# A change to a kernel

A Trainium2 kernel in Tile. Each change is traced through the code before it is run; then its result is given, and at the end why.

## The inputs

From the reference program:

~~~python
D_MODEL = 1024
BATCH = 1
SEQ = 256
DEPTH = 4
N_MIXERS = 3
N_A = (DEPTH + 2) // N_MIXERS
N_B = (DEPTH + 1) // N_MIXERS
N_C = DEPTH // N_MIXERS
DA_HEADS = 8
DA_HEAD_DIM = 64
DA_QK = 2 * DA_HEADS * DA_HEAD_DIM
DA_V = DA_HEADS * 2 * DA_HEAD_DIM
HG_EXPAND = 128
HG_HEADS = D_MODEL // HG_EXPAND
HG_KDIM = HG_EXPAND
HG_VDIM = D_MODEL // HG_HEADS
HG_FDIM = HG_HEADS * HG_KDIM
HG_CHUNK = 64
SW_Q_HEADS = 16
SW_KV_HEADS = 2
SW_HEAD_DIM = 64
SW_GROUP = SW_Q_HEADS // SW_KV_HEADS
SW_WINDOW = 128
SW_IN = SW_Q_HEADS * SW_HEAD_DIM + 2 * SW_KV_HEADS * SW_HEAD_DIM
N_BUCKETS = 32
MAX_DISTANCE = 128
N_BIAS_HEADS = 16
BLOCK = 128
D_FF = 4 * D_MODEL
PLE_DIM = 256
ALPHA = (2 * DEPTH) ** 0.25
BETA = (8 * DEPTH) ** -0.25
LN_EPS = 1e-5
RMS_EPS = 1e-6
kernel_name = "hybrid_diffattn_hgrn2_swa_sink_trunk"
_drawn_inputs = setup_inputs
def setup_inputs(seed: int = 0) -> dict:
    key = jax.random.key(seed)
    ks = jax.random.split(key, 24)
    f32 = jnp.float32
    D = D_MODEL
    def nrm(k, shape, scale):
        return jax.random.normal(k, shape, f32) * scale
    return {
        "x": nrm(ks[0], (BATCH, SEQ, D), 1.0),
        "p": nrm(ks[1], (DEPTH, BATCH, SEQ, PLE_DIM), 1.0),
        "rel_bias": nrm(ks[2], (N_BUCKETS, N_BIAS_HEADS), 0.5),
        "hg_lower_bound": nrm(ks[3], (DEPTH, HG_FDIM), 0.1),
        "da_w_in": nrm(ks[4], (N_A, D, 2 * DA_QK + DA_V), D ** -0.5),
        "da_lambda": nrm(ks[5], (N_A, 4, DA_HEAD_DIM), 0.1),
        "da_subln": 1.0 + nrm(ks[6], (N_A, 2 * DA_HEAD_DIM), 0.02),
        "da_w_out": nrm(ks[7], (N_A, DA_V, D), DA_V ** -0.5 * BETA),
        "hg_w_in": nrm(ks[8], (N_B, D, 2 * HG_FDIM + 2 * D), D ** -0.5),
        "hg_gnorm": 1.0 + nrm(ks[9], (N_B, HG_VDIM), 0.02),
        "hg_w_out": nrm(ks[10], (N_B, D, D), D ** -0.5 * BETA),
        "sw_w_in": nrm(ks[11], (N_C, D, SW_IN), D ** -0.5),
        "sw_sinks": nrm(ks[12], (N_C, SW_Q_HEADS), 0.5),
        "sw_w_out": nrm(ks[13], (N_C, SW_Q_HEADS * SW_HEAD_DIM, D), (SW_Q_HEADS * SW_HEAD_DIM) ** -0.5 * BETA),
        "ln_g": 1.0 + nrm(ks[14], (DEPTH, 2, D), 0.02),
        "ln_b": nrm(ks[15], (DEPTH, 2, D), 0.02),
        "w_up": nrm(ks[16], (DEPTH, D, D_FF), D ** -0.5),
        "w_down": nrm(ks[17], (DEPTH, D_FF, D), D_FF ** -0.5 * BETA),
        "w_ple": nrm(ks[18], (DEPTH, PLE_DIM, D), PLE_DIM ** -0.5 * 0.5),
        "w_ple_gate": nrm(ks[19], (DEPTH, D, D), D ** -0.5),
    }
def setup_inputs(seed=0):
    import zlib
    import numpy as np
    out = dict(_drawn_inputs(seed))
    spreads = {}
    factors = {'hg_lower_bound': 8.0, 'da_subln': 8.0, 'hg_gnorm': 21.524, 'sw_sinks': 8.0}
    for name, (base, spread) in spreads.items():
        noise = np.random.default_rng([zlib.crc32(name.encode()), seed]).standard_normal(out[name].shape)
        drawn = base * np.exp(spread * noise) if base else spread * noise
        out[name] = jnp.asarray(drawn.astype(out[name].dtype))
    for name, factor in factors.items():
        out[name] = (out[name] * factor).astype(out[name].dtype)
    return out
~~~

## The kernel

This version passes the check below. Parts that the changes do not touch are left out, as marked.

~~~python
import math
import numpy as np
import concourse.bass as bass
from concourse import mybir
from concourse.masks import make_identity
F32 = mybir.dt.float32
F32R = mybir.dt.float32r
BF16 = mybir.dt.bfloat16
U8 = mybir.dt.uint8
AF = mybir.ActivationFunctionType
ALU = mybir.AluOpType
PSUM = bass.MemoryType.PSUM
DRAM = bass.MemoryType.DRAM
P = 128
D = 1024
S = 256
KT = D // P
DEPTH = 4
ALPHA = (2 * DEPTH) ** 0.25
LN_EPS = 1e-5
RMS_EPS = 1e-6
NEG = -1.0e30
UL = 384
LEVELS = [1, 2, 4, 8, 16, 32, 64]
CH = 2048
HC = 1024
WBUF = 8
RBUF = 3
LS, LV, RV = 3, 2, 1
TAIL = 3
WARM = 10
NA = (2, 2, 3, 2)
def backward(ap):
    dims = [list(d) for d in ap.ap]
    step, n = dims[-1]
    dims[-1] = [-step, n]
    return bass.AP(ap.tensor, ap.offset + (n - 1) * step, dims)
class Weights:
    def __init__(self, tiles):
        self.tiles = tiles
    def sl(self, o, n):
        h, r = o // HC, o % HC
        return [t[h][:, r : r + n] for t in self.tiles]
class Tokens(list):
    def __init__(self, both):
        super().__init__([both[:, :, 0, :], both[:, :, 1, :]])
        self.both = both
class Trunk:
    def __init__(self, tc, ctx, ins, out):
# ... lines 50 to 59 left out
        self.cp = ec(tc.tile_pool(name="cp", bufs=1))
        self.wp = ec(tc.tile_pool(name="wp", bufs=1))
        self.hp = ec(tc.tile_pool(name="hp", bufs=1))
        self.sp = ec(tc.tile_pool(name="sp", bufs=4))
        self.ps = ec(tc.tile_pool(name="ps", bufs=4, space=PSUM))
        self.dr = ec(tc.tile_pool(name="dr", bufs=1, space=DRAM))
    def nm(self, s):
        self.n += 1
        return f"{s}_{self.n}"
    def mm_ps(self):
        return self.ps.tile([P, 512], F32, name=self.nm("mm"), tag="mm")
    def acc_ps(self):
        return self.ps.tile([P, 512], F32, name=self.nm("acc"), tag="acc")
    def push(self, gen):
        self.queue.append(gen)
        return gen
    def fill(self, us):
        while us > 0.05 and self.queue:
            try:
                us -= next(self.queue[0])
            except StopIteration:
                self.queue.pop(0)
    def fill_to(self, gen):
        while any(g is gen for g in self.queue):
            try:
                next(self.queue[0])
            except StopIteration:
                self.queue.pop(0)
    def fill_all(self):
        while self.queue:
            self.fill_to(self.queue[0])
    def split(self, hi, lo, src):
        return (
            self.nc.scalar.activation(hi, src, AF.Copy),
            self.nc.vector.tensor_tensor(lo, src, hi.bitcast(F32), op=ALU.subtract),
        )
    def mark(self, engine, r, lag):
        self.marks[engine].append((self.wpos + lag, r.ins.name))
    def behind(self, r, engine):
        for n, name in reversed(self.marks[engine]):
            if self.wpos > n:
                self.tc.add_manual_dep(
                    r.ins, name,
                    mybir.DependencyInfo(
                        mybir.DependencyClass.NoSync, mybir.DependencyReason.DATA
                    ),
                    reason="order",
                )
                break
    def raw(self, shape):
        return self.wp.tile(shape, F32, name=self.nm("wr"), tag="wr", bufs=RBUF)
    def preload(self, pieces=1):
        self.ahead.append(self.read_w(pieces))
    def load_w(self, pieces=1):
        return self.ahead.pop(0) if self.ahead else self.read_w(pieces)
    def read_w(self, pieces):
        nc = self.nc
# ... lines 117 to 122 left out
        tiles = [[], []]
        for o in range(0, CH, HC):
            for t, tag in zip(tiles, ("wh", "wl")):
                t.append(self.wp.tile([P, HC], F32R, name=self.nm(tag), tag=tag, bufs=WBUF))
            step = min(self.step, CH // pieces)
            for r in range(0, HC, step):
# ... lines 129 to 133 left out
                self.behind(b, "v")
        return Weights(tiles)
    def mm3(self, out, l, r, start, stop):
        mm = self.nc.tensor.matmul
        mm(out, l[0], r[0], start=start, stop=False)
        mm(out, l[0], r[1], start=False, stop=False)
        mm(out, l[1], r[0], start=False, stop=stop)
    def tokmm(self, out, hT, kts, blk, w, offs, start, stop, n=512):
        sl = slice(blk * P, blk * P + P)
        for i, kt in enumerate(kts):
            self.mm3(
                out, [x[:, kt, sl] for x in hT], w.sl(offs[i], n),
                start and i == 0, stop and i == len(kts) - 1,
            )
            yield 0.65 * n / 512
    def colmm(self, bank, hT, w, col, width):
        mm = self.nc.tensor.matmul
        ws = [w.sl(kt * width + col, P) for kt in range(KT)]
        for kt, (wh, _) in enumerate(ws):
            mm(bank, wh, hT.both[:, kt].rearrange("p a t -> p (a t)"), start=kt == 0, stop=False)
            yield 0.23
        for kt, (_, wl) in enumerate(ws):
            mm(bank[:, S:], wl, hT[0][:, kt, :], start=False, stop=kt == KT - 1)
            yield 0.12
    def join(self, out, bank, rev=False):
        x = self.wp.tile([P, S], F32, name=self.nm("cr"), tag="cr", bufs=2)
        self.nc.scalar.copy(x, bank[:, S:])
        views = [y.rearrange("p (b t) -> p b t", b=2) for y in (out, bank[:, :S], x)]
        if rev:
            views[1:] = [backward(y) for y in views[1:]]
        self.nc.vector.tensor_tensor(*views, op=ALU.add)
    def col2(self, hT, done):
        w = self.load_w()
        for c in range(2):
            ps = self.mm_ps()
            yield from self.colmm(ps, hT, w, c * P, 256)
            done(c, ps)
    def half(self, hT, evac, first=False):
        ws, ps = {}, {}
# ... lines 173 to 175 left out
        for blk, c in order:
            if c not in ws:
                ws[c] = self.load_w(4 if first else 1)
            if c == 0:
                ps[blk] = self.mm_ps()
# ... lines 181 to 186 left out
    def part(self, hT, w, c, blk, pieces):
        for ps, (o, n) in pieces:
            yield from self.tokmm(
                ps, hT, (2 * c, 2 * c + 1), blk, w, (o, 1024 + o), c == 0, c == 3, n=n
            )
    def new_hT(self):
        t = self.hp.tile([P, KT, 2, S], F32R, name=self.nm("hT"), tag="hT", bufs=2)
        return Tokens(t)
    def load_x(self, blk, k, pool):
        xr = pool.tile([P, 4, P], F32, name=self.nm("qk"), tag="qk", bufs=3)
        self.nc.sync.dma_start(xr, self.ins["xT"][blk][:, k : k + 4])
        sl = slice(blk * P, blk * P + P)
        self.split(self.hT[0][:, k : k + 4, sl], self.hT[1][:, k : k + 4, sl], xr)
    def setup(self):
        nc, cp = self.nc, self.cp
        self.hT = self.new_hT()
        z = self.wp.tile([P, 512], BF16, name="z", tag="cr", bufs=2)
        nc.vector.memset(z, 0.0)
        pz = self.acc_ps()
        for _ in range(WARM):
            nc.tensor.matmul(pz, z[:, :P], z, start=True, stop=True)
        self.ident = cp.tile([P, P], F32, name="ident")
        make_identity(nc, self.ident)
        self.mhalf = cp.tile([P, 4], F32, name="mhalf")
        nc.gpsimd.memset(self.mhalf, -0.5)
    def bias_rows(self, pool):
        nc, cp, ins = self.nc, self.cp, self.ins
        rb = cp.tile([32, 16], F32, name="rb")
        oh = pool.tile([32, UL], F32, name=self.nm("aT"), tag="aT", bufs=6)
        nc.sync.dma_start(rb, ins["rel_bias"])
        nc.sync.dma_start(oh, ins["onehot"])
        mk = pool.tile([16, 2, UL], F32, name=self.nm("e"), tag="e", bufs=2)
        nc.sync.dma_start(mk, ins["bmask"].rearrange("a i -> (a i)").partition_broadcast(16))
        pu = self.acc_ps()
        nc.tensor.matmul(pu[:16, :UL], rb, oh, start=True, stop=True)
        self.ud = []
        for a in range(2):
            u = pool.tile([16, UL], F32, name=self.nm("aT"), tag="aT", bufs=6)
# ... lines 225 to 227 left out
            d = self.dr.tile([16, UL], F32, name=f"ud{a}")
            nc.sync.dma_start(d, u)
            self.ud.append(d)
    def setup3(self):
        self.h = [self.hp.tile([P, D], F32, name=f"h{b}") for b in range(2)]
        for b in range(2):
            self.nc.sync.dma_start(self.h[b], self.ins["x"][b * P : b * P + P, :])
    def bias_tile(self, pool):
        return pool.tile([P, 16, 256], F32, name=self.nm("bt"), tag="bt", bufs=1)
    def load_bias(self, bt, a, lo, hi):
        d = self.ud[a]
        src = bass.AP(d.tensor, d.offset + lo * UL, [[1, P], [UL, hi - lo], [1, 256]])
        self.nc.sync.dma_start(bt[:, lo:hi], src)
    def load_ln(self, i, j):
        g = self.hp.tile([P, D], F32, name=self.nm("lng"), tag="lng", bufs=1)
        b = self.hp.tile([P, D], F32, name=self.nm("lnb"), tag="lnb", bufs=1)
        self.nc.sync.dma_start(g, self.ins["ln_g"][i, j].partition_broadcast(P))
        self.nc.sync.dma_start(b, self.ins["ln_b"][i, j].partition_broadcast(P))
        return g, b
    def rpow(self, out, var, scale, eps):
        nc = self.nc
        n = var.shape[-1]
        t = self.sp.tile([P, n], F32, name=self.nm("rp"), tag=f"rp{n}")
        nc.vector.tensor_scalar(t, var, scale, eps, op0=ALU.mult, op1=ALU.add)
        nc.gpsimd.tensor_tensor(out, t, self.mhalf[:, :n], op=ALU.pow)
    def to_hT(self, src, blk, hT):
        nc = self.nc
        sl = slice(blk * P, blk * P + P)
        for hf in range(2):
            pt = self.mm_ps()
            for j in range(4):
                c = (hf * 4 + j) * P
                nc.tensor.transpose(pt[:, j * P : j * P + P], src[:, c : c + P], self.ident)
            ks = slice(hf * 4, hf * 4 + 4)
            pv = pt.rearrange("p (k t) -> p k t", k=4)
            self.split(hT[0][:, ks, sl], hT[1][:, ks, sl], pv)
    def layer_norm(self, blk, acc, gb):
        nc = self.nc
        h = self.h[blk]
        st = self.sp.tile([P, 2, 6], F32, name=self.nm("bs"), tag="bs")
# ... lines 268 to 271 left out
        mv = self.sp.tile([P, 2], F32, name=self.nm("mv"), tag="mv")
        nc.vector.bn_aggr(mv, st)
        rs = self.sp.tile([P, 1], F32, name=self.nm("rs"), tag="rs")
        self.rpow(rs, mv[:, 1:2], 1.0, LN_EPS)
        for hf in range(2):
            s = slice(hf * 512, hf * 512 + 512)
            nc.vector.scalar_tensor_tensor(
                h[:, s], h[:, s], mv[:, 0:1], gb[0][:, s], op0=ALU.subtract, op1=ALU.mult
            )
        for hf in range(2):
            s = slice(hf * 512, hf * 512 + 512)
            nc.vector.scalar_tensor_tensor(
                h[:, s], h[:, s], rs, gb[1][:, s], op0=ALU.mult, op1=ALU.add
            )
    def out_begin(self, oT):
        self.wo, self.po, self.oT = [], {}, oT
    def out_part(self, c, blk):
        def gen():
            if c == 0:
                self.po[blk] = [self.mm_ps() for _ in range(2)]
            if blk == 0:
                self.wo.append(self.load_w())
            yield from self.part(
                self.oT, self.wo[c], c, blk, list(zip(self.po[blk], ((0, 512), (512, 512))))
            )
        return self.push(gen())
    def out_end(self, i, later):
        self.fill_all()
        gb = self.load_ln(i, 0)
        hT = self.new_hT()
        self.layer_norm(0, self.po[0], gb)
        for c in later:
            self.out_part(c, 1)
        def norm1():
            self.layer_norm(1, self.po[1], gb)
            yield 0.0
        self.push(norm1())
        if self.pp is None:
            for p in self.ple(i):
                self.push(p)
        self.fill(5.9)
        self.to_hT(self.h[0], 0, hT)
        self.fill_all()
        self.hT = hT
    def ple(self, i):
# ... lines 317 to 319 left out
        def gen(blk):
            if blk == 0:
                pr = self.raw([P, 2, S])
                nc.sync.dma_start(pr, self.ins["pT"][i])
                for t in ("prh", "prl"):
                    ph.append(
                        self.wp.tile([P, 2, S], F32R, name=self.nm(t), tag=t, bufs=1)
# ... lines 327 to 329 left out
            pp = self.hp.tile([P, D], F32, name=self.nm("pp"), tag=f"pp{blk}")
            pps.append(pp)
            for hf in range(2):
                ps = self.mm_ps()
                yield from self.tokmm(
                    ps, ph, (0, 1), blk, w[0], (hf * 512, 1024 + hf * 512), True, True
                )
                nc.scalar.copy(pp[:, hf * 512 : hf * 512 + 512], ps)
        return [gen(0), gen(1)]
    def ffn(self, i, last):
        nc, tc = self.nc, self.tc
        hT = self.hT
        NJ = 16
        with tc.tile_pool(name=f"fp{i}", bufs=4) as fp:
            pad = fp.tile([P, 96], F32, name=self.nm("pad"), tag="pad", bufs=1)
            nc.gpsimd.memset(pad[:, :1], 0.0)
            us = {}
            def new_u(j):
                us[j] = [
                    fp.tile([P, 2, S], F32R, name=self.nm(t), tag=t, bufs=TAIL + 2)
                    for t in ("uh", "ul")
                ]
            def relu2(ps, n):
                r = fp.tile([P, 512], F32, name=self.nm("r"), tag="r", bufs=2)[:, :n]
                x = nc.scalar.activation(r, ps, AF.Relu)
                x = nc.vector.tensor_tensor(r, r, r, op=ALU.mult)
                self.mark("v", x, RV)
                return r
            wa = {}
            def up_tok(js, blk):
# ... lines 360 to 365 left out
                kn = KT // len(js)
                for c, w in enumerate(wa[js]):
                    yield from self.tokmm(
                        ps[:, :n], hT, range(kn * c, kn * c + kn), blk, w,
# ... lines 370 to 372 left out
                def fin():
                    for i, j in enumerate(js):
                        pt = self.mm_ps()
                        for c in range(2):
                            o = (2 * i + c) * P
                            nc.tensor.transpose(
                                pt[:, c * P : c * P + P], r[:, o : o + P], self.ident
                            )
                        sl = slice(blk * P, blk * P + P)
                        pv = pt[:, :256].rearrange("p (k t) -> p k t", k=2)
                        self.split(us[j][0][:, :, sl], us[j][1][:, :, sl], pv)
                fins.append(fin)
            def up(j):
                r = fp.tile([P, 512], F32, name=self.nm("r"), tag="r", bufs=2)
                def done(c, ps):
                    self.join(r[:, c * S : c * S + S], ps)
                yield from self.col2(hT, done)
                nc.vector.scalar_tensor_tensor(r, r, 0.0, r, op0=ALU.max, op1=ALU.mult)
                new_u(j)
                self.split(us[j][0], us[j][1], r.rearrange("p (k t) -> p k t", k=2))
# ... lines 393 to 408 left out
            def down(j, w, blk, hf):
                yield from self.tokmm(
                    acc[blk][hf], us[j], (0, 1), blk, w,
                    (hf * 512, 1024 + hf * 512), j == 0, j == NJ - 1,
                )
# ... lines 414 to 448 left out
            wg = [self.load_w() for _ in range(4)]
            h3 = None if last else self.new_hT()
            for blk in range(2):
                cols = [(0, 512), (512, 512)]
                if last and blk == 1:
                    cols = [(0, 512), (512, 256), (768, 256)]
                ps = [self.mm_ps()[:, :n] for _, n in cols]
                pieces = list(zip(ps, cols))
                for group in (pieces,) if blk == 0 else [[x] for x in pieces]:
                    for c in range(4):
                        self.push(self.part(h2, wg[c], c, blk, group))
                if blk == 0:
                    self.fill(8.13)
                    self.to_hT(self.h[1], 1, h2)
                if blk == 1 and not last:
                    self.fill(4.05)
                    self.to_hT(self.h[0], 0, h3)
                self.fill_all()
                h, pp = self.h[blk], self.pp[blk]
                for acc1, (o, n) in pieces:
                    s = slice(o, o + n)
                    sg = fp.tile([P, 512], F32, name=self.nm("sg"), tag="sg", bufs=2)[:, :n]
                    nc.scalar.activation(sg, acc1, AF.Sigmoid)
                    nc.vector.tensor_tensor(sg, sg, pp[:, s], op=ALU.mult)
                    nc.vector.tensor_tensor(h[:, s], h[:, s], sg, op=ALU.add)
                    if last:
                        nc.sync.dma_start(self.out[blk * P : blk * P + P, s], h[:, s])
            self.hT = h3
            self.pp = None
    def finish_hT(self):
        self.fill(3.25)
        self.to_hT(self.h[1], 1, self.hT)
    def diff_attention(self, i):
        nc, tc, ins = self.nc, self.tc, self.ins
        j = i // 3
        lam_init = 0.8 - 0.6 * math.exp(-0.3 * i)
        spans = (slice(0, P), slice(P, 384))
        bspans = (slice(P, S), slice(0, S))
        with tc.tile_pool(name=f"ap{i}", bufs=2) as ap:
            hT = self.hT
            v = ap.tile([P, 2, D], F32, name=self.nm("v"), tag="v", bufs=1)
            def vhalf(hf, first=False):
                def evac(blk, ps):
                    nc.scalar.copy(v[:, blk, hf * 512 : hf * 512 + 512], ps)
                return self.push(self.half(hT, evac, first))
            v0 = vhalf(0, i == 0)
            if i > 0:
                self.finish_hT()
                bt = self.bias_tile(ap)
                self.load_bias(bt, 0, 0, 16)
            else:
                self.load_x(0, 0, ap)
                self.fill(2.6)
# ... lines 502 to 508 left out
            lamt = ap.tile([P, 4, 64], F32, name=self.nm("lam"), tag="lam", bufs=1)
# ... lines 510 to 512 left out
            sub = ap.tile([P, P], F32, name=self.nm("sub"), tag="sub", bufs=1)
            nc.sync.dma_start(sub, ins["da_subln"][j].partition_broadcast(P))
            ls = ap.tile([P, 2], F32, name=self.nm("ls"), tag="ls", bufs=1)
            lj = ap.tile([P, 64], F32, name=self.nm("lj"), tag="lj", bufs=1)
# ... lines 517 to 521 left out
            nc.scalar.activation(ls, ls, AF.Exp)
            nlam = ap.tile([P, 1], F32, name=self.nm("nlam"), tag="nlam", bufs=1)
            nc.vector.tensor_tensor(nlam, ls[:, 1:2], ls[:, 0:1], op=ALU.subtract)
            nc.vector.tensor_scalar(nlam, nlam, -lam_init, None, op0=ALU.add)
            oT = self.new_hT()
            qks, es, aTs, recs, pos, osb = {}, {}, {}, {}, {}, {}
            def qk_gen(hd):
                def done(c, ps):
                    if c == 0:
                        qks[hd] = ap.tile([P, 2, S], F32, name=self.nm("qk"), tag="qk", bufs=3)
                    self.join(qks[hd][:, c, :], ps, c == 0)
                return self.push(self.col2(hT, done))
            def soft(hd):
                qk = qks.pop(hd)
                e = ap.tile([P, 2, 384], F32, name=self.nm("e"), tag="e", bufs=2)
                mx = self.sp.tile([P, 2, 2], F32, name=self.nm("mx"), tag="mx")
                sm = self.sp.tile([P, 2, 2], F32, name=self.nm("sm"), tag="sm")
                scs = [self.acc_ps() for _ in range(2)]
                rows = [slice(64 * m, 64 * m + 64) for m in range(2)]
                for sc, r in zip(scs, rows):
                    nc.tensor.matmul(
                        sc[:, 0:P], qk[r, 0, 0:P], qk[r, 1, 0:P], start=True, stop=True
                    )
                for sc, r in zip(scs, rows):
                    nc.tensor.matmul(
                        sc[:, P:384], qk[r, 0, P:S], qk[r, 1, :], start=True, stop=True
                    )
                for m, sc in enumerate(scs):
                    for b, s in enumerate(spans):
                        nc.vector.tensor_tensor_reduce(
                            out=e[:, m, s], in0=sc[:, s], in1=bt[:, 2 * hd + m, bspans[b]],
                            op0=ALU.add, op1=ALU.max, scale=1.0, scalar=-3.0e38,
                            accum_out=mx[:, b, m : m + 1],
                        )
                self.mark('v', nc.vector.tensor_scalar(mx, mx, -0.125, None, op0=ALU.mult), LV)
                for m in range(2):
                    for b, s in enumerate(spans):
                        x = nc.scalar.activation(
                            e[:, m, s], e[:, m, s], AF.Exp, bias=mx[:, b, m : m + 1],
                            scale=0.125, accum_out=sm[:, b, m : m + 1],
                        )
                self.mark("s", x, LS)
                rec = self.sp.tile([P, 2, 2], F32, name=self.nm("rec"), tag="rec", bufs=8)
                nc.vector.reciprocal(rec, sm)
                cf = self.sp.tile([P, 2], F32, name=self.nm("cf"), tag="cf")
                nc.vector.scalar_tensor_tensor(
                    cf, rec[:, :, 1], nlam, sm[:, :, 0], op0=ALU.mult, op1=ALU.mult
                )
                for b, s in enumerate(spans):
                    nc.vector.scalar_tensor_tensor(
                        e[:, 0, s], e[:, 1, s], cf[:, b : b + 1], e[:, 0, s],
                        op0=ALU.mult, op1=ALU.add,
                    )
                es[hd], recs[hd] = e, rec
            def attT(hd):
                e = es.pop(hd)
                pt = self.mm_ps()
                for n in range(3):
                    s = slice(n * P, n * P + P)
                    nc.tensor.transpose(pt[:, s], e[:, 0, s], self.ident)
                aT = ap.tile([P, 384], F32, name=self.nm("aT"), tag="aT", bufs=6)
                nc.scalar.copy(aT, pt[:, :384])
                aTs[hd] = aT
            def pv(hd):
                aT, rec = aTs.pop(hd), recs.pop(hd)
                c = slice(hd * P, hd * P + P)
                po = self.acc_ps()
                mm = nc.tensor.matmul
                mm(po[:, 0:P], aT[:, 0:P], v[:, 0, c], start=True, stop=True)
                mm(po[:, P:S], aT[:, P:S], v[:, 0, c], start=True, stop=False)
                mm(po[:, P:S], aT[:, S:384], v[:, 1, c], start=False, stop=True)
                sq = self.sp.tile([P, 2], F32, name=self.nm("sq"), tag="sq")
                o = ap.tile([P, S], F32, name=self.nm("o"), tag="o", bufs=2)
                for b in range(2):
                    s = slice(b * P, b * P + P)
                    nc.scalar.activation(
                        o[:, s], po[:, s], AF.Square, scale=rec[:, b, 0:1],
                        accum_out=sq[:, b : b + 1],
                    )
                rs = self.sp.tile([P, 2], F32, name=self.nm("rs2"), tag="rs2")
                self.rpow(rs, sq, 1.0 / P, RMS_EPS)
                nc.vector.scalar_tensor_tensor(
                    rs, rs, 1.0 - lam_init, rec[:, :, 0], op0=ALU.mult, op1=ALU.mult
                )
                for b in range(2):
                    s = slice(b * P, b * P + P)
                    nc.vector.scalar_tensor_tensor(
                        o[:, s], po[:, s], rs[:, b : b + 1], sub, op0=ALU.mult, op1=ALU.mult
                    )
                osb[hd], pos[hd] = o, po
            def outT(hd):
                o, pt = osb.pop(hd), pos.pop(hd)
                for b in range(2):
                    s = slice(b * P, b * P + P)
                    nc.tensor.transpose(pt[:, S + b * P : S + b * P + P], o[:, s], self.ident)
                self.split(
                    *(x[:, hd, :].rearrange("p (b t) -> p b t", b=2) for x in oT),
                    backward(pt[:, S:].rearrange("p (b t) -> p b t", b=2)),
                )
            gens = [qk_gen(hd) for hd in range(8)]
            v1 = vhalf(1)
            self.fill_to(v0)
            if i == 0:
                bt = self.bias_tile(ap)
                self.load_bias(bt, 0, 0, 2)
            for hd in range(8):
                self.fill_to(gens[hd])
                self.fill(2.93)
                if i == 0 and hd == 0:
                    self.load_bias(bt, 0, 2, 6)
                if i == 0 and hd == 1:
                    self.load_bias(bt, 0, 6, 16)
                if i == 0 and hd == 3:
                    self.setup3()
                soft(hd)
                if hd > 0:
                    attT(hd - 1)
                self.fill(2.6)
                if 0 <= hd - 2 < 4:
                    outT(hd - 2)
                if 0 <= hd - 1 < 4:
                    pv(hd - 1)
            self.fill(0)
            attT(7)
            self.fill_to(v1)
            self.out_begin(oT)
            for c, blk in ((0, 0), (1, 0), (0, 1), (1, 1)):
                self.out_part(c, blk)
            pv(4)
            self.fill(1.3)
            pv(5)
            self.fill(1.3)
            pv(6)
            outT(4)
            self.fill(1.95)
            pv(7)
            outT(5)
            self.fill(1.63)
            outT(6)
            self.fill(1.3)
            outT(7)
            self.fill_all()
            self.out_part(2, 0)
            self.out_part(3, 0)
            self.out_end(i, (2, 3))
    def swa(self, i):
        nc, tc, ins = self.nc, self.tc, self.ins
        spans = (slice(0, P), slice(P, 384))
        bspans = (slice(P, S), slice(0, S))
        with tc.tile_pool(name=f"ap{i}", bufs=2) as ap:
            hT = self.hT
            for p in self.ple(i):
                self.push(p)
            self.finish_hT()
            oT = self.new_hT()
            kv = ap.tile([P, 2, S], F32, name=self.nm("kv"), tag="kv", bufs=1)
            v = ap.tile([P, 2, P], F32, name=self.nm("v"), tag="v", bufs=1)
            def kv_done(c, ps):
                self.join(kv[:, c, :], ps)
            kvg = self.push(self.col2(hT, kv_done))
            bt = self.bias_tile(ap)
            self.load_bias(bt, 1, 0, 16)
            sk = ap.tile([P, 16], F32, name=self.nm("sk"), tag="sk", bufs=1)
            nc.sync.dma_start(sk, ins["sw_sinks"][0].partition_broadcast(P))
            sk8 = ap.tile([P, 16], F32, name=self.nm("sk8"), tag="sk8", bufs=1)
            nc.vector.tensor_scalar(sk8, sk, 8.0, None, op0=ALU.mult)
            qs, es, aTs = {}, {}, {}
            def q_gen(c):
                def done(n, ps):
                    q = ap.tile([P, S], F32, name=self.nm("q"), tag="q", bufs=6)
                    self.join(q, ps, True)
                    qs[2 * c + n] = q
                return self.push(self.col2(hT, done))
            def soft(a):
                q = qs.pop(a)
                e = ap.tile([P, 2, 384], F32, name=self.nm("e"), tag="e", bufs=3)
                mx = self.sp.tile([P, 2, 2], F32, name=self.nm("mx"), tag="mx")
                sm = self.sp.tile([P, 2, 2], F32, name=self.nm("sm"), tag="sm")
                scs = [self.acc_ps() for _ in range(2)]
                rows = [slice(64 * g, 64 * g + 64) for g in range(2)]
                for sc, r in zip(scs, rows):
                    nc.tensor.matmul(sc[:, 0:P], q[r, 0:P], kv[r, 0, 0:P], start=True, stop=True)
                for sc, r in zip(scs, rows):
                    nc.tensor.matmul(sc[:, P:384], q[r, P:S], kv[r, 0, :], start=True, stop=True)
                for g, sc in enumerate(scs):
                    for b in range(2):
                        nc.vector.tensor_tensor_reduce(
                            out=e[:, g, spans[b]], in0=sc[:, spans[b]],
                            in1=bt[:, 8 * g + a, bspans[b]],
                            op0=ALU.add, op1=ALU.max, scale=1.0, scalar=-3.0e38,
                            accum_out=mx[:, b, g : g + 1],
                        )
                skb = [
                    t[:, a::8].unsqueeze(1).to_broadcast([P, 2, 2]) for t in (sk8, sk)
                ]
                nc.vector.tensor_tensor(mx, mx, skb[0], op=ALU.max)
                self.mark('v', nc.vector.tensor_scalar(mx, mx, -0.125, None, op0=ALU.mult), LV)
                se = self.sp.tile([P, 2, 2], F32, name=self.nm("se"), tag="se")
                nc.vector.tensor_tensor(se, mx, skb[1], op=ALU.add)
                for g in range(2):
                    for b, s in enumerate(spans):
                        nc.scalar.activation(
                            e[:, g, s], e[:, g, s], AF.Exp, bias=mx[:, b, g : g + 1],
                            scale=0.125, accum_out=sm[:, b, g : g + 1],
                        )
                self.mark("s", nc.scalar.activation(se, se, AF.Exp), LS)
                nc.vector.tensor_tensor(sm, sm, se, op=ALU.add)
                nc.vector.reciprocal(sm, sm)
                for g in range(2):
                    for b, s in enumerate(spans):
                        nc.vector.tensor_scalar(
                            e[:, g, s], e[:, g, s], sm[:, b, g : g + 1], None, op0=ALU.mult
                        )
                es[a] = e
            def attT(a):
                e = es.pop(a)
                aTs[a] = []
                for g in range(2):
                    pt = self.acc_ps()
                    for n in range(3):
                        s = slice(n * P, n * P + P)
                        nc.tensor.transpose(pt[:, s], e[:, g, s], self.ident)
                    t = ap.tile([P, 384], F32, name=self.nm("aT"), tag=f"aT{g}", bufs=3)
                    nc.scalar.copy(t, pt[:, :384])
                    aTs[a].append(t)
            def pv(a):
                aT = aTs.pop(a)
                po = self.acc_ps()
                mm = nc.tensor.matmul
                for g in range(2):
                    r = slice(64 * g, 64 * g + 64)
                    mm(po[r, 0:P], v[:, 0, r], aT[g][:, 0:P], start=True, stop=True)
                    mm(po[r, P:S], v[:, 0, r], aT[g][:, P:S], start=True, stop=False)
                    mm(po[r, P:S], v[:, 1, r], aT[g][:, S:384], start=False, stop=True)
                self.split(
                    *(x[:, a, :].rearrange("p (b t) -> p b t", b=2) for x in oT),
                    backward(po[:, :S].rearrange("p (b t) -> p b t", b=2)),
                )
            gens = [q_gen(c) for c in range(4)]
            self.fill_to(kvg)
            self.fill(2.6)
            pt = self.acc_ps()
            for b in range(2):
                s = slice(b * P, b * P + P)
                nc.tensor.transpose(pt[:, s], kv[:, 1, s], self.ident)
            nc.scalar.copy(v.rearrange("p a t -> p (a t)"), pt[:, :S])
            for a in range(8):
                if a % 2 == 0:
                    self.fill_to(gens[a // 2])
                self.fill(1.3)
                soft(a)
                self.fill(3.25)
                if a > 1:
                    pv(a - 2)
                self.fill(0.65)
                if a > 0:
                    attT(a - 1)
            self.out_begin(oT)
            for c, blk in ((0, 0), (1, 0), (0, 1)):
                self.out_part(c, blk)
            self.fill(3.9)
            pv(6)
            self.fill(1.3)
            attT(7)
            self.fill(2.6)
            pv(7)
            self.fill_all()
            self.out_part(2, 0)
            self.out_part(3, 0)
            self.out_end(i, (1, 2, 3))
    def hgrn2(self, i):
        nc, tc, ins = self.nc, self.tc, self.ins
        with tc.tile_pool(name=f"ap{i}", bufs=2) as ap:
            hT = self.hT
            v = ap.tile([P, 2, D], F32, name=self.nm("v"), tag="v", bufs=1)
            sg = ap.tile([P, 2, D], F32, name=self.nm("sgt"), tag="sgt", bufs=1)
            def ihalf(hf):
                def evac(blk, ps):
                    nc.scalar.copy(v[:, blk, hf * 512 : hf * 512 + 512], ps)
                return self.push(self.half(hT, evac))
            i0 = ihalf(0)
            self.finish_hT()
            hl = ap.tile([P, DEPTH, KT], F32, name=self.nm("hl"), tag="hl", bufs=1)
            nc.sync.dma_start(hl, ins["hg_lb"])
            hm = ap.tile([P, KT], F32, name=self.nm("hm"), tag="hm", bufs=1)
# ... lines 807 to 816 left out
            lb = ap.tile([P, KT], F32, name=self.nm("lb"), tag="lb", bufs=1)
            ol = ap.tile([P, KT], F32, name=self.nm("ol"), tag="ol", bufs=1)
            for d in range(1, i + 1):
                if d == 1:
                    nc.vector.tensor_tensor(lb, hl[:, d, :], hm, op=ALU.mult)
                else:
                    nc.vector.tensor_tensor(ol, hl[:, d, :], hm, op=ALU.mult)
                    nc.vector.tensor_tensor(lb, lb, ol, op=ALU.add)
            nc.vector.tensor_scalar(ol, lb, -1.0, 1.0, op0=ALU.mult, op1=ALU.add)
            gn = ap.tile([P, P], F32, name=self.nm("gn"), tag="gn", bufs=1)
            nc.sync.dma_start(gn, ins["hg_gnorm"][0].partition_broadcast(P))
            NL = len(LEVELS)
            lmask = ap.tile([P, NL, 256], U8, name=self.nm("lm"), tag="lm", bufs=1)
# ... lines 830 to 834 left out
            )
            oT = self.new_hT()
            def ghalf(hf):
                def evac(blk, ps):
                    t = sg[:, blk, hf * 512 : hf * 512 + 512]
                    nc.scalar.activation(t, ps, AF.Sigmoid)
                    nc.vector.tensor_tensor(t, t, ps, op=ALU.mult)
                    t3 = t.rearrange("p (a d) -> p a d", a=4)
                    nc.vector.tensor_tensor(
                        t3, t3, gn.unsqueeze(1).to_broadcast([P, 4, P]), op=ALU.mult
                    )
                return self.push(self.half(hT, evac))
            qt, Qt, Kt, Ft, At, Xt, ot, pt_ = {}, {}, {}, {}, {}, {}, {}, {}
            def qf_gen(pr):
                qt[pr] = ap.tile([P, 2, S], F32, name=self.nm("hq"), tag="hq")
                Ft[pr] = ap.tile([P, 2, S], F32, name=self.nm("f"), tag="f")
                for a in range(2):
                    hd = 2 * pr + a
                    def done(c, ps):
                        x = ap.tile([P, S], F32, name=self.nm("sig"), tag="sig", bufs=3)
                        self.join(x, ps)
                        if c == 0:
                            y = ap.tile([P, S], F32, name=self.nm("sig"), tag="sig", bufs=3)
                            nc.scalar.activation(y, x, AF.Sigmoid)
                            nc.vector.tensor_tensor(qt[pr][:, a, :], x, y, op=ALU.mult)
                        else:
                            nc.scalar.activation(x, x, AF.Sigmoid)
                            nc.vector.tensor_scalar(
                                Ft[pr][:, a, :], x, ol[:, hd : hd + 1], lb[:, hd : hd + 1],
                                op0=ALU.mult, op1=ALU.add,
                            )
                    yield from self.col2(hT, done)
                Qt[pr] = ap.tile([P, 2, S], F32, name=self.nm("QP"), tag="QP")
                Kt[pr] = ap.tile([P, 2, S], F32, name=self.nm("KS"), tag="KS")
                nc.vector.tensor_scalar(Kt[pr], Ft[pr], -1.0, 1.0, op0=ALU.mult, op1=ALU.add)
                nc.vector.tensor_tensor(Qt[pr], qt[pr], Ft[pr], op=ALU.mult)
            def decay(pr):
                q, QP, KS, f = qt.pop(pr), Qt.pop(pr), Kt.pop(pr), Ft.pop(pr)
                A = ap.tile([P, 4, P], F32, name=self.nm("A"), tag="A", bufs=3)
                pd = self.acc_ps()
                for a in range(2):
                    for b in range(2):
                        s = slice(b * P, b * P + P)
                        n = 2 * a + b
                        nc.tensor.matmul(
                            pd[:, n * P : n * P + P], KS[:, a, s], q[:, a, s], start=True, stop=True
                        )
                nc.vector.tensor_tensor(
# ... lines 883 to 885 left out
                T = f.rearrange("p a t -> p (a t)")
                for lv, h in enumerate(LEVELS):
                    runs = [(0, 32), (64, 96)] if h == 32 else [(0, 64 if h == 64 else P)]
                    pl = self.acc_ps()
                    Qr = QP.rearrange("p a (n two h) -> p a n two h", two=2, h=h)
                    for a in range(2):
                        for b in range(2):
                            n = 2 * a + b
                            g = 64 // h // len(runs)
                            w = 64 // len(runs)
                            for r, (lo, hi) in enumerate(runs):
                                o = n * 64 + r * w
                                n0 = (b * len(runs) + r) * g
# ... lines 899 to 916 left out
                    if h < 64:
                        T2 = ap.tile([P, n2], F32, name=self.nm("T"), tag=f"T{h}")
                        nc.vector.tensor_tensor(T2, Tv[:, :, 0], Tv[:, :, 1], op=ALU.mult)
                        T = T2
# ... lines 921 to 936 left out
                AX = ap.tile([P, 2, P], F32, name=self.nm("AX"), tag="AX", bufs=3)
                nc.scalar.copy(AX.rearrange("p a t -> p (a t)"), px[:, :S])
                At[pr], Xt[pr] = A, AX
            def pv(pr):
                A, AX = At.pop(pr), Xt.pop(pr)
                po = self.acc_ps()
                mm = nc.tensor.matmul
                for a in range(2):
                    c = slice((2 * pr + a) * P, (2 * pr + a) * P + P)
                    o0 = po[:, 2 * a * P : 2 * a * P + P]
                    o1 = po[:, (2 * a + 1) * P : (2 * a + 1) * P + P]
                    mm(o0, A[:, 2 * a, :], v[:, 0, c], start=True, stop=True)
                    mm(o1, AX[:, a, :], v[:, 0, c], start=True, stop=False)
                    mm(o1, A[:, 2 * a + 1, :], v[:, 1, c], start=False, stop=True)
                o = ap.tile([P, 4, P], F32, name=self.nm("o"), tag="o")
                sq = self.sp.tile([P, 4], F32, name=self.nm("sq4"), tag="sq4")
                for n in range(4):
                    nc.scalar.activation(
                        o[:, n, :], po[:, n * P : n * P + P], AF.Square, accum_out=sq[:, n : n + 1]
                    )
                rs = self.sp.tile([P, 4], F32, name=self.nm("rs4"), tag="rs4")
                self.rpow(rs, sq, 1.0 / P, RMS_EPS)
                ot[pr] = (o, po, rs)
            def norm(pr):
                o, po, rs = ot[pr]
                for a in range(2):
                    c = slice((2 * pr + a) * P, (2 * pr + a) * P + P)
                    for b in range(2):
                        n = 2 * a + b
                        nc.vector.scalar_tensor_tensor(
                            o[:, n, :], po[:, n * P : n * P + P], rs[:, n : n + 1], sg[:, b, c],
                            op0=ALU.mult, op1=ALU.mult,
                        )
            def outT(pr):
                o, _, _ = ot.pop(pr)
                pt = self.acc_ps()
                for n in range(4):
                    nc.tensor.transpose(pt[:, n * P : n * P + P], o[:, n, :], self.ident)
                ks = slice(2 * pr, 2 * pr + 2)
                self.split(oT[0][:, ks, :], oT[1][:, ks, :], pt.rearrange("p (k t) -> p k t", k=2))
# ... lines 977 to 1011 left out
    def run(self, depth=DEPTH):
        self.setup()
        for i in range(depth):
            self.step = 512
            (self.diff_attention, self.hgrn2, self.swa)[i % 3](i)
            self.step = HC
            self.ffn(i, i == depth - 1)
def build(tc, ins, out, depth=DEPTH):
    from contextlib import ExitStack
    with ExitStack() as ctx:
        Trunk(tc, ctx, ins, out).run(depth)
def _cols(w, cols):
    return w[:, cols].reshape(KT, P, len(cols)).transpose(1, 0, 2).reshape(P, -1)
def _half(w):
    t = w.reshape(2, 4, P, 512).transpose(0, 2, 1, 3).reshape(2, P, CH)
    return [t[0], t[1]]
def _rows(w):
    t = w.reshape(-1, 2, P, D).transpose(0, 2, 1, 3).reshape(-1, P, CH)
    return [x for x in t]
def _ffn_chunks(up, down, gate, na):
    def upc(j):
        return _cols(up, np.arange(256 * j, 256 * j + 256))
# ... lines 1034 to 1059 left out
            def qf(hd):
                return _cols(w, np.concatenate([hd * 128 + r128, 1024 + hd * 128 + r128]))
# ... lines 1062 to 1112 left out
def kernel(**inputs):
# ... lines 1114 to 1119 left out
    for name, arr in packed.items():
        arrays[f"in_{name}_dram"] = arr
        aps[name] = nc.dram_tensor(
            f"in_{name}_dram", arr.shape, mybir.dt.from_np(arr.dtype), kind="ExternalInput"
        ).ap()
    out = nc.dram_tensor("out_0_dram", (1, S, D), F32, kind="ExternalOutput").ap()
# ... lines 1126 to 1130 left out
~~~

## The check

Each version is built for the chip and then run in the instruction-level simulator with its race detector on. The run must end, and the outputs must be finite and agree with the reference within bounds. A version can fail by a data race, a semaphore race, a deadlock, NaN or inf, wrong values, a read of memory that it has not written, or a refusal by the build. The simulator fills memory that was never written with NaN and refuses most reads of bytes that still belong to an earlier tile. Tile gives a tile its slot at its first write; tiles of one tag take their slots in the order in which the code first writes them, while other ready work may be reordered; a deadlock over slots is found when the kernel is built. The race detector takes semaphore waits and drains, with what follows from them, as order. Queue order serves between TensorE's matmuls and transposes, except in the row-tile case below; on another engine it does not order a compute instruction's write after an earlier compute instruction's read, whatever the distance. It also counts as data races, when nothing orders them, two engines on one PSUM bank and 32-partition quadrant, reads included; two matmuls from different row tiles of one tiling mode into one bank and quadrant; and two Pool instructions in which different Q7 cores both read or both write the same 16 partitions, the cores being counted from each operand's start partition. A wait on an engine's compute instruction covers its earlier compute instructions. Most reads of SBUF or PSUM bytes last written under another tensor's name are refused, padding included.

## Change 1, to the kernel above

~~~diff
--- before.py
+++ after.py
@@ -193,7 +193,7 @@
         t = self.hp.tile([P, KT, 2, S], F32R, name=self.nm("hT"), tag="hT", bufs=2)
         return Tokens(t)
     def load_x(self, blk, k, pool):
-        xr = pool.tile([P, 4, P], F32, name=self.nm("qk"), tag="qk", bufs=3)
+        xr = pool.tile([P, 4, P], F32, name=self.nm("qk"), tag="qk", bufs=4)
         self.nc.sync.dma_start(xr, self.ins["xT"][blk][:, k : k + 4])
         sl = slice(blk * P, blk * P + P)
         self.split(self.hT[0][:, k : k + 4, sl], self.hT[1][:, k : k + 4, sl], xr)
@@ -283,6 +283,22 @@
             nc.vector.scalar_tensor_tensor(
                 h[:, s], h[:, s], rs, gb[1][:, s], op0=ALU.mult, op1=ALU.add
             )
+    def scores(self, qs, ks):
+        ps = [[self.acc_ps() for _ in range(2)] for _ in range(2)]
+        sc = [
+            [[ps[b][m][:, i * (P + P * b) : (i + 1) * (P + P * b)] for b in range(2)]
+             for m in range(2)]
+            for i in range(2)
+        ]
+        for b in range(2):
+            for i in range(2):
+                for m in range(2):
+                    r = slice(64 * m, 64 * m + 64)
+                    self.nc.tensor.matmul(
+                        sc[i][m][b], qs[i][r, b * P : b * P + P], ks[i][r, 0 : b * P + P],
+                        start=True, stop=True,
+                    )
+        return sc
     def out_begin(self, oT):
         self.wo, self.po, self.oT = [], {}, oT
     def out_part(self, c, blk):
@@ -528,28 +544,22 @@
             def qk_gen(hd):
                 def done(c, ps):
                     if c == 0:
-                        qks[hd] = ap.tile([P, 2, S], F32, name=self.nm("qk"), tag="qk", bufs=3)
+                        qks[hd] = ap.tile([P, 2, S], F32, name=self.nm("qk"), tag="qk", bufs=4)
                     self.join(qks[hd][:, c, :], ps, c == 0)
                 return self.push(self.col2(hT, done))
-            def soft(hd):
-                qk = qks.pop(hd)
+            def soft2(hd):
+                qk = [qks.pop(hd), qks.pop(hd + 1)]
+                sc = self.scores([x[:, 0] for x in qk], [x[:, 1] for x in qk])
+                for i in range(2):
+                    soft(hd + i, sc[i])
+            def soft(hd, sc):
                 e = ap.tile([P, 2, 384], F32, name=self.nm("e"), tag="e", bufs=2)
                 mx = self.sp.tile([P, 2, 2], F32, name=self.nm("mx"), tag="mx")
                 sm = self.sp.tile([P, 2, 2], F32, name=self.nm("sm"), tag="sm")
-                scs = [self.acc_ps() for _ in range(2)]
-                rows = [slice(64 * m, 64 * m + 64) for m in range(2)]
-                for sc, r in zip(scs, rows):
-                    nc.tensor.matmul(
-                        sc[:, 0:P], qk[r, 0, 0:P], qk[r, 1, 0:P], start=True, stop=True
-                    )
-                for sc, r in zip(scs, rows):
-                    nc.tensor.matmul(
-                        sc[:, P:384], qk[r, 0, P:S], qk[r, 1, :], start=True, stop=True
-                    )
-                for m, sc in enumerate(scs):
-                    for b, s in enumerate(spans):
+                for b, s in enumerate(spans):
+                    for m in range(2):
                         nc.vector.tensor_tensor_reduce(
-                            out=e[:, m, s], in0=sc[:, s], in1=bt[:, 2 * hd + m, bspans[b]],
+                            out=e[:, m, s], in0=sc[m][b], in1=bt[:, 2 * hd + m, bspans[b]],
                             op0=ALU.add, op1=ALU.max, scale=1.0, scalar=-3.0e38,
                             accum_out=mx[:, b, m : m + 1],
                         )
@@ -623,27 +633,30 @@
             self.fill_to(v0)
             if i == 0:
                 bt = self.bias_tile(ap)
-                self.load_bias(bt, 0, 0, 2)
-            for hd in range(8):
-                self.fill_to(gens[hd])
+                self.load_bias(bt, 0, 0, 4)
+            for hd in range(0, 8, 2):
+                self.fill_to(gens[hd + 1])
                 self.fill(2.93)
                 if i == 0 and hd == 0:
-                    self.load_bias(bt, 0, 2, 6)
-                if i == 0 and hd == 1:
-                    self.load_bias(bt, 0, 6, 16)
-                if i == 0 and hd == 3:
+                    self.load_bias(bt, 0, 4, 8)
+                if i == 0 and hd == 2:
+                    self.load_bias(bt, 0, 8, 16)
                     self.setup3()
-                soft(hd)
-                if hd > 0:
-                    attT(hd - 1)
+                last = (hd - 2, hd - 1) if hd > 0 else ()
+                for n in last:
+                    attT(n)
+                soft2(hd)
                 self.fill(2.6)
-                if 0 <= hd - 2 < 4:
-                    outT(hd - 2)
-                if 0 <= hd - 1 < 4:
+                if 0 < hd <= 4:
+                    pv(hd - 2)
+                    self.fill(1.3)
                     pv(hd - 1)
-            self.fill(0)
-            attT(7)
+                    self.fill(2.6)
+                    for n in last:
+                        outT(n)
             self.fill_to(v1)
+            for n in (6, 7):
+                attT(n)
             self.out_begin(oT)
             for c, blk in ((0, 0), (1, 0), (0, 1), (1, 1)):
                 self.out_part(c, blk)
@@ -692,21 +705,18 @@
                     self.join(q, ps, True)
                     qs[2 * c + n] = q
                 return self.push(self.col2(hT, done))
-            def soft(a):
-                q = qs.pop(a)
-                e = ap.tile([P, 2, 384], F32, name=self.nm("e"), tag="e", bufs=3)
+            def soft2(a):
+                sc = self.scores([qs.pop(a), qs.pop(a + 1)], [kv[:, 0]] * 2)
+                for i in range(2):
+                    soft(a + i, sc[i])
+            def soft(a, sc):
+                e = ap.tile([P, 2, 384], F32, name=self.nm("e"), tag="e", bufs=4)
                 mx = self.sp.tile([P, 2, 2], F32, name=self.nm("mx"), tag="mx")
                 sm = self.sp.tile([P, 2, 2], F32, name=self.nm("sm"), tag="sm")
-                scs = [self.acc_ps() for _ in range(2)]
-                rows = [slice(64 * g, 64 * g + 64) for g in range(2)]
-                for sc, r in zip(scs, rows):
-                    nc.tensor.matmul(sc[:, 0:P], q[r, 0:P], kv[r, 0, 0:P], start=True, stop=True)
-                for sc, r in zip(scs, rows):
-                    nc.tensor.matmul(sc[:, P:384], q[r, P:S], kv[r, 0, :], start=True, stop=True)
-                for g, sc in enumerate(scs):
-                    for b in range(2):
+                for b in range(2):
+                    for g in range(2):
                         nc.vector.tensor_tensor_reduce(
-                            out=e[:, g, spans[b]], in0=sc[:, spans[b]],
+                            out=e[:, g, spans[b]], in0=sc[g][b],
                             in1=bt[:, 8 * g + a, bspans[b]],
                             op0=ALU.add, op1=ALU.max, scale=1.0, scalar=-3.0e38,
                             accum_out=mx[:, b, g : g + 1],
@@ -765,28 +775,33 @@
                 s = slice(b * P, b * P + P)
                 nc.tensor.transpose(pt[:, s], kv[:, 1, s], self.ident)
             nc.scalar.copy(v.rearrange("p a t -> p (a t)"), pt[:, :S])
-            for a in range(8):
-                if a % 2 == 0:
-                    self.fill_to(gens[a // 2])
+            def pv2(a):
+                pv(a)
+                pv(a + 1)
+            def attT2(a):
+                attT(a)
+                attT(a + 1)
+            for a in range(0, 8, 2):
+                self.fill_to(gens[a // 2])
                 self.fill(1.3)
-                soft(a)
+                if a > 2:
+                    pv2(a - 4)
+                if a == 6:
+                    self.out_begin(oT)
+                    for c, blk in ((0, 0), (1, 0), (0, 1)):
+                        self.out_part(c, blk)
+                soft2(a)
                 self.fill(3.25)
-                if a > 1:
-                    pv(a - 2)
-                self.fill(0.65)
                 if a > 0:
-                    attT(a - 1)
-            self.out_begin(oT)
-            for c, blk in ((0, 0), (1, 0), (0, 1)):
-                self.out_part(c, blk)
-            self.fill(3.9)
-            pv(6)
+                    attT2(a - 2)
             self.fill(1.3)
-            attT(7)
+            pv2(4)
+            self.fill(1.95)
+            attT2(6)
+            self.out_part(2, 0)
             self.fill(2.6)
-            pv(7)
+            pv2(6)
             self.fill_all()
-            self.out_part(2, 0)
             self.out_part(3, 0)
             self.out_end(i, (1, 2, 3))
     def hgrn2(self, i):
~~~

### Trace

1. Hunks in order.
- `load_x`: tag "qk" bufs 3 to 4.
- New `scores`: four "acc" PSUM tiles `ps[b][m]`, eight matmuls, column slices by head `i`.
- `qk_gen`: "qk" bufs 4; `soft2` pops two heads; `soft` takes `sc`, loops b outer, m inner.
- Differential attention loop: step 2, bias loads (0,4), (4,8), (8,16), `attT`, `pv`, `outT` regrouped; touches "e" (2), "aT" (6), "o" (2), "rec" (8), "acc" (4), "mm" (4).
- `swa`: `soft2`, "e" bufs 3 to 4.
- `swa` loop: `pv2`, `attT2`, earlier `out_begin` and `out_part`; touches "q" (6), "aT0"/"aT1" (3), "mm", `oT`.

2. Shapes in `scores`. For b=0, `i * (P + P * b)` gives columns 0:128 and 128:256; lhsT `qs[i][r, 0:128]`, rhs `ks[i][r, 0:128]`, output [128,128]. For b=1 the columns are 0:256 and 256:512; lhsT `[r,128:256]`, rhs `[r,0:256]`, output [128,256], ending at column 512, inside one bank. Operands are SBUF fp32 starting at partition 0 or 64. `sc[i][m][b]` has width 128 or 256, matching `spans` (128, 256) and `bspans`.

3. Do two row tiles write one bank? `r = slice(64 * m, ...)` selects the row tile and `ps[b][m]` selects the bank, so each bank is written by one row tile only; heads i=0 and i=1 share it in queue order. Does the second `start=True` spoil the first head's scores? The Trainium skill, "PSUM — Partial Sum Buffer", says the first-matmul flag clears the written bits and leaves the data. Every matmul here is `start=True, stop=True`, so nothing accumulates afterwards. The only readers are VectorE `tensor_tensor_reduce` calls with one PSUM input each.

4. "acc" slots in differential attention. `soft2` needs all four, first written in the order ps[0][0], ps[0][1], ps[1][0], ps[1][1], and freed after head hd+1's reduces.
- hd=0: four scores; `pz` was released long before; `bias_rows` reads `pu` ahead of the bias loads.
- hd=2: scores take four; `pv(0)`, `pv(1)` take two after the reduces; `outT(0)`, `outT(1)` write and read `pt[:, S:]` of those tiles and release them.
- hd=4: the same with heads 2, 3. hd=6: four scores, no `pv`.
- Tail: `pv(4)`, `pv(5)`, `pv(6)` hold 3; `outT(4)` 2; `pv(7)` 3; then released.
The peak is four, and every release precedes the next demand in program order.

5. "e" with bufs=2. Head hd+1's reduces need a second "e" slot while e(hd) is live. `for n in last: attT(n)` stands before `soft2(hd)`, so e(hd-2) and e(hd-1) are read by their transposes first, and both slots are free. `attT(6)`, `attT(7)` follow the loop. The `mk` tile of the same tag is read in `bias_rows`, with no dependence on scores.

6. Other tags. "aT": heads 0, 1 die at hd=2, heads 2, 3 at hd=4, heads 4 to 7 are live in the tail: 4 of 6. "rec": heads 4 to 7 live, 4 of 8. "o": `pv(0)`, `pv(1)` hold both slots until `outT`. In the tail `pv(6)` writes a third "o" before `outT(4)` in program order; `outT(4)` needs only o(4) and po(4), both already in place, so it is ready work that frees the slot.

7. "qk" with bufs=4. After `fill_to(gens[hd + 1])`, two tiles are live. A `col2` column costs 8×0.23 + 8×0.12 = 2.8, and `done` runs only after the last yield, a head costing 5.6. `fill(2.93)` therefore opens at most qks[hd+2]: three live when the scores run. Later fills come after the score matmuls that release two. The same bufs value stands at both printed "qk" sites.

8. Bias. Heads 0, 1 read `bt[:, 2 * hd + m]` rows 0 to 3, loaded by `load_bias(bt, 0, 0, 4)`. Rows 4 to 7 load at hd=0 for heads 2, 3; rows 8 to 15 load at hd=2 for heads 4 to 7. `setup3` still runs once, at hd=2, before `layer_norm` reads `h`. `pv(0)` to `pv(3)` read `v` columns 0:512 from v0; `pv(4)` onward follow `fill_to(v1)`.

9. "mm" in differential attention. `attT` tiles are written, copied and released at once. In the tail `attT(6)`, `attT(7)` precede `out_part`, whose po[0] and po[1] then hold all four banks; parts c=0, 1 read `oT` kt 0 to 3, written at hd=2 and hd=4.

10. `swa` loop by hand.
- a=0: soft 0, 1. a=2: soft 2, 3 ("e" holds 4 of 4), `attT2(0)`.
- a=4: `pv2(0)`, soft 4, 5 (e2 to e5), `attT2(2)`.
- a=6: `pv2(2)`, soft 6, 7, `attT2(4)`. Tail: `pv2(4)`, `attT2(6)`, `pv2(6)`.
Each "aT{g}" tag holds at most two of three, since `pv2` precedes the next `attT2`. The "acc" tiles in `attT` and `pv` are transient and come after the score reads or before the score writes. "q": `fill(3.25)` at a=0 plus `fill(1.3)` run at most two columns ahead; at most about four of six are live.

11. Does an output part read `oT` before it is written? `part` reads kt `(2 * c, 2 * c + 1)`. At a=6 parts (0,0), (1,0), (0,1) read kt 0 to 3, and `pv2(2)` stands above the push. `out_part(2, 0)` reads kt 4, 5 and is pushed after `pv2(4)`. `out_part(3, 0)` reads kt 6, 7 after `pv2(6)`. Block 0 accumulates c=0, 1, 2, 3 in queue order; block 1 gets c=0, then `out_end(i, (1, 2, 3))`. `self.wo[c]` is appended in order 0, 1, 2, 3. At a=6 `fill_to(gens[3])` has drained the queue, so no `col2` needs "mm" while po holds four banks, and `load_w` order stays q chunks, then output chunks.

12. SBUF growth. "qk" gains 4×128×4 = 2048 bytes per partition in layers 0 and 3; the `swa` "e" gains 2×384×4 = 3072 bytes. The `swa` pool comes to kv 2048 + v 1024 + bt 16384 + q 6144 + e 12288 + aT 9216 + 128 = 47232 bytes. The differential pool comes to v 8192 + bt 16384 + qk 8192 + e 6144 + aT 9216 + o 2048 + about 1.8 KiB, near 52000 bytes. The whole total cannot be formed: parts of `__init__`, `read_w`, `ple` and `ffn` are left out.

13. Weighing. No slot cycle, early read, bank conflict or index error was found. The open risk is a build refusal for 2 KiB more SBUF in the differential pool. The riskiest new access is the shared score bank under concurrent row tiles, closed by `ps[b][m]` being indexed by the same `m` as `r`; next is the two-slot "e" tag, closed by `attT(n)` ahead of `soft2(hd)`. The forecast is a pass.

Verdict before the run: it passes the check (chance of passing: 72 in 100).

### Result

The version passed the check. It also gave the right result on a Trainium2 chip.

## Why change 1 passed

A near version failed with a data race:

~~~text
PsumBankConflict: PSUM bank conflict (core 0): PE WRITE(acc_61_378) and the earlier PE WRITE(acc_61_378) both use PSUM bank 1, partitions 0-31, and nothing orders them: the earlier instruction is PE instruction #153 and engine PE is only synchronized with PE instructions through #133. PSUM collision: two Tensor Engine matmuls from different row tiles (stationary operands at SBUF partitions 0 and 64, tiling mode 64x128) write the same PSUM bank quadrant (partitions 0-127 and 0-127) without ordering. The PE array runs different row tiles of one tiling mode concurrently; on trn2 this is NRT error 1004 (PSUM_COLLISION) at 4 or more fp32 columns per matmul and silently wrong sums at 1-2 columns.
[cut]
~~~

From that version to this one:

~~~diff
--- before.py
+++ after.py
@@ -285,18 +285,18 @@
             )
     def scores(self, qs, ks):
-        x, y, z = [self.acc_ps() for _ in range(3)]
+        ps = [[self.acc_ps() for _ in range(2)] for _ in range(2)]
         sc = [
-            [(x[:, (2 * i + m) * P : (2 * i + m) * P + P], (z, y)[m][:, i * S : i * S + S])
+            [[ps[b][m][:, i * (P + P * b) : (i + 1) * (P + P * b)] for b in range(2)]
              for m in range(2)]
             for i in range(2)
         ]
-        for i, m, b in (
-            (0, 0, 0), (0, 1, 1), (1, 0, 0), (0, 0, 1), (1, 1, 1), (1, 0, 1), (0, 1, 0), (1, 1, 0)
-        ):
-            r = slice(64 * m, 64 * m + 64)
-            self.nc.tensor.matmul(
-                sc[i][m][b], qs[i][r, b * P : b * P + P], ks[i][r, 0 : b * P + P],
-                start=True, stop=True,
-            )
+        for b in range(2):
+            for i in range(2):
+                for m in range(2):
+                    r = slice(64 * m, 64 * m + 64)
+                    self.nc.tensor.matmul(
+                        sc[i][m][b], qs[i][r, b * P : b * P + P], ks[i][r, 0 : b * P + P],
+                        start=True, stop=True,
+                    )
         return sc
     def out_begin(self, oT):
~~~

The weakest place is `scores`, where `r = slice(64 * m, 64 * m + 64)` puts the stationary operand at SBUF partition 0 or 64, so `m` is the row tile. The Trainium skill, "PSUM — Partial Sum Buffer", states that two TensorE writes from different row tiles of one tiling mode into one bank and quadrant collide. The line `ps = [[self.acc_ps() for _ in range(2)] for _ in range(2)]`, sliced as `ps[b][m]`, gives each row tile its own bank. The two heads `i` share a bank from the same row tile, where queue order serves.

The near version used three tiles. Its b=1 scores went to `(z, y)[m]`, one tile per row tile, but all four b=0 scores went into `x` at `(2 * i + m) * P`. The message matches: two PE writes to `acc_61_378`, operands at partitions 0 and 64, nothing ordering them. The pair is likely (0, 1, 0) against an earlier m=0 write into `x`. Issuing the m=1 writes into `x` last gave no order, and disjoint columns did not help. Message and skill page agree. That version on a chip: not run.

The original kernel was protected the same way, by `zip(scs, rows)`.

The trace in hindsight. The forecast was right. Step 3 decided it: each `ps[b][m]` bank is written by one row tile only.

Step 10's "run at most two columns ahead" is loose, not false: the fills of one pass total 1.3 + 3.25 = 4.55 against 2.8 per column, and `fill_to(gens[a // 2])` opens the next pass, so at most one column completes ahead. Its bound of four "q" tiles holds.

Steps 4 and 5 rested partly on left-out lines: the readers of `pu` and `mk` in `bias_rows`. Step 6 leaned on `outT(4)` being reordered ahead of `pv(6)`; the build found no deadlock. The result also settles the SBUF doubt of steps 12 and 13.

To carry over. When matmuls whose stationary operands start at partitions 0 and 64 are packed into fewer PSUM tiles, check that the index choosing the row tile also chooses the tile. Disjoint columns and issue order do not separate two row tiles of one tiling mode in one bank and quadrant.
